# A change to a kernel

A Trainium2 kernel in Tile for eight cores. Each change is traced through the code before it is run; then its result is given, and at the end why.

## The inputs

From the reference program:

~~~python
D_MODEL = 1024
BATCH = 1
SEQ = 1024
DEPTH = 1
CHUNK = 64
LEFT_CHUNKS = 8
BAND = (LEFT_CHUNKS + 1) * CHUNK
ATT_HEADS = 8
ATT_HEAD_DIM = 64
ATT_WIDTH = ATT_HEADS * ATT_HEAD_DIM
MAX_REL = 128
LRU_WIDTH = D_MODEL
LRU_BLOCKS = 16
LRU_BLOCK = LRU_WIDTH // LRU_BLOCKS
CONV_WIDTH = 4
LRU_C = 8.0
D_FF = 2816
N_SUB = 3
EPS = 1e-6
PROJ_SIZES = (ATT_WIDTH, ATT_WIDTH, ATT_WIDTH, LRU_WIDTH, LRU_WIDTH, D_MODEL, D_MODEL)
PROJ_WIDTH = sum(PROJ_SIZES)
kernel_name = "hybrid_chunked_attn_rglru_macaron_block"
_drawn_inputs = setup_float32
def setup_float32(seed: int = 0) -> dict:
    key = jax.random.key(0)
    ks = jax.random.split(key, 24)
    L, D, F, W = DEPTH, D_MODEL, D_FF, LRU_WIDTH
    nrm = lambda k, shape, fan_in: jax.random.normal(k, shape, jnp.float32) * (fan_in ** -0.5)
    u = jax.random.uniform(ks[20], (L, W), jnp.float32, 0.9, 0.999)
    p = u ** (1.0 / LRU_C)
    lam = jnp.log(p) - jnp.log1p(-p)
    return {
        "x": jax.random.normal(ks[0], (BATCH, SEQ, D), jnp.float32),
        "c": jax.random.normal(ks[1], (BATCH, D), jnp.float32),
        "w_ada": nrm(ks[2], (L, D, N_SUB * 3 * D), D) * 0.5,
        "b_ada": 0.02 * jax.random.normal(ks[3], (L, N_SUB * 3 * D), jnp.float32),
        "norm_pre": 1.0 + 0.05 * jax.random.normal(ks[4], (L, N_SUB, D), jnp.float32),
        "norm_post": 1.0 + 0.05 * jax.random.normal(ks[5], (L, N_SUB, D), jnp.float32),
        "ffn1_w_gu": nrm(ks[6], (L, D, 2 * F), D),
        "ffn1_w_down": nrm(ks[7], (L, F, D), F),
        "w_in": nrm(ks[8], (L, D, PROJ_WIDTH), D),
        "rel_bias": 0.5 * jax.random.normal(ks[9], (L, ATT_HEADS, 2 * MAX_REL + 1), jnp.float32),
        "conv_w": nrm(ks[10], (L, CONV_WIDTH, W), CONV_WIDTH),
        "conv_b": 0.02 * jax.random.normal(ks[11], (L, W), jnp.float32),
        "lru_wa": nrm(ks[12], (L, LRU_BLOCKS, LRU_BLOCK, LRU_BLOCK), LRU_BLOCK),
        "lru_ba": 0.02 * jax.random.normal(ks[13], (L, W), jnp.float32),
        "lru_wx": nrm(ks[14], (L, LRU_BLOCKS, LRU_BLOCK, LRU_BLOCK), LRU_BLOCK),
        "lru_bx": 0.02 * jax.random.normal(ks[15], (L, W), jnp.float32),
        "lru_lambda": lam,
        "w_att_o": nrm(ks[16], (L, ATT_WIDTH, D), ATT_WIDTH),
        "w_rec_o": nrm(ks[17], (L, W, D), W),
        "w_out": nrm(ks[18], (L, D, D), D),
        "ffn2_w_gu": nrm(ks[19], (L, D, 2 * F), D),
        "ffn2_w_down": nrm(ks[21], (L, F, D), F),
    }
def setup_float32(seed=0):
    import zlib
    import numpy as np
    out = dict(_drawn_inputs(seed))
    spreads = {}
    factors = {'norm_post': 3.156, 'rel_bias': 3.193, 'conv_b': 3.043, 'lru_ba': 26.935, 'lru_bx': 8.0}
    for name, (base, spread) in spreads.items():
        noise = np.random.default_rng([zlib.crc32(name.encode()), seed]).standard_normal(out[name].shape)
        drawn = base * np.exp(spread * noise) if base else spread * noise
        out[name] = __import__('jax').numpy.asarray(drawn.astype(out[name].dtype))
    for name, factor in factors.items():
        out[name] = (out[name] * factor).astype(out[name].dtype)
    return out
def setup_inputs():
    return {k: jnp.asarray(v).astype(jnp.bfloat16) for k, v in setup_float32(0).items()}
~~~

## The kernel

This version passes the check below.

~~~python
import concourse.bass as bass
from concourse import mybir
from concourse.kernels.custom_comms.operand import DstId, get_peer_info, remote_transfer
from concourse.libnrt import PhysicalAddress, logical_to_physical_core_id
BF = mybir.dt.bfloat16
F32 = mybir.dt.float32
ACTF = mybir.ActivationFunctionType
ALU = mybir.AluOpType
AX = mybir.AxisListType
EIGHT = ("core_a", "core_b", "hbm")
D = 1024
DFF = 2816
FL = DFF // 8
EPS = 1e-6
NEG = -1.0e30
def input_shard_spec():
    return {
        "x": (None, EIGHT, None),
        "c": (None, EIGHT),
        "w_ada": (None, EIGHT, None),
        "rel_bias": (None, EIGHT, None),
        "conv_w": (None, None, EIGHT),
        "conv_b": (None, EIGHT),
        "lru_wa": (None, EIGHT, None, None),
        "lru_ba": (None, EIGHT),
        "lru_wx": (None, EIGHT, None, None),
        "lru_bx": (None, EIGHT),
        "lru_lambda": (None, EIGHT),
    }
def kernel(tc, ins, outs):
    nc = tc.nc
    out = outs[0]
    GROUP = [list(range(8))]
    pid = nc.sync.partition_id()
    from contextlib import ExitStack
    with ExitStack() as es:
        P = lambda name, bufs=1, **k: es.enter_context(tc.sbuf_pool(name=name, bufs=bufs, **k))
        dst = P("dst")
        cst = P("cst")
        wts = P("wts")
        reg = P("reg")
        work = P("work", 2)
        psum = es.enter_context(tc.psum_pool(name="mm", bufs=4))
        psum2 = es.enter_context(tc.psum_pool(name="mm2", bufs=2))
        es.enter_context(tc.manual_schedule(engines={mybir.EngineType.PE}))
        hta = dst.tile([128, 8, 8, 128], BF, name="hta")
        htb = dst.tile([128, 8, 8, 128], BF, name="htb")
        ract = dst.tile([128, 22, 128], BF, name="ract")
        rrec = dst.tile([128, 8, 128], BF, name="rrec")
        rg = dst.tile([128, 8, 256], BF, name="rg")
        ratt = dst.tile([128, 4, 128], BF, name="ratt")
        rmod0 = dst.tile([128, 8, 16], F32, name="rmod0")
        rmod1 = dst.tile([128, 8, 56], F32, name="rmod1")
        def after(dma, *insts):
            for i in insts:
                tc.add_manual_dep(dma.ins, i.ins.name, mybir.DependencyInfo(mybir.DependencyClass.Sync, mybir.DependencyReason.DATA),
                                  reason="load behind the exchange")
        def behind(inst, prev):
            tc.add_manual_dep(inst.ins, prev.ins.name, mybir.DependencyInfo(mybir.DependencyClass.NoSync, mybir.DependencyReason.DATA),
                              reason="issue order")
            return inst
        xb0 = cst.tile([128, 1024], BF, name="xb0")
        nc.sync.dma_start(out=xb0[:], in_=ins["x"][0])
        ccol = cst.tile([128, 1], BF, name="ccol")
        nc.sync.dma_start(out=ccol[:], in_=ins["c"][0].rearrange("(p o) -> p o", o=1))
        rb = cst.tile([1, 257], BF, name="rb")
        rflip = cst.tile([128, 2], BF, name="rflip")
        ada = wts.tile([128, 9216], BF, name="ada", tag="A")
        nc.sync.dma_start(out=ada[:, 0:2048], in_=ins["w_ada"][0][:, 0:2048])
        def load_gu(name):
            g = wts.tile([128, 8, FL], BF, name=name + "g", tag="wg")
            u = wts.tile([128, 8, FL], BF, name=name + "u", tag="wu")
            src = ins[name][0]
            d = nc.sync.dma_start(out=g[:], in_=src[:, bass.ds(pid * FL, FL)].rearrange("(k p) f -> p k f", p=128))
            second = lambda: nc.sync.dma_start(out=u[:], in_=src[:, bass.ds(pid * FL + DFF, FL)].rearrange("(k p) f -> p k f", p=128))
            return g, u, d, second
        wg1, wu1, _, load_u1 = load_gu("ffn1_w_gu")
        vrow = cst.tile([128, 128], BF, name="vrow")
        nc.sync.dma_start(out=vrow[0:72, :], in_=ins["b_ada"][0].rearrange("(j p) -> j p", p=128))
        nc.sync.dma_start(out=vrow[72:96, :], in_=ins["norm_pre"][0].rearrange("s (j p) -> (s j) p", p=128))
        nc.sync.dma_start(out=vrow[96:120, :], in_=ins["norm_post"][0].rearrange("s (j p) -> (s j) p", p=128))
        def load_down(name, *behind):
            t = reg.tile([128, 22, 1024], BF, name=name, offset=0)
            src = ins[name][0].rearrange("(R t q) d -> t R q d", t=22, q=16)
            for a in range(22):
                after(nc.sync.dma_start(out=t[:, a, :], in_=src[a]), *behind)
            return t
        vrow2 = cst.tile([8, 128], BF, name="vrow2")
        wina = wts.tile([128, 8, 384], BF, name="wina")
        winb = wts.tile([128, 8, 320], BF, name="winb")
        win = ins["w_in"][0]
        def load_win(dst_ap, base, n):
            d = nc.sync.dma_start(out=dst_ap, in_=win[:, bass.ds(pid * n + base, n)].rearrange("(k p) f -> p k f", p=128))
            after(d, lastac)
        def load_mixer():
            load_win(wina[:, :, 128:256], 1536, 128)
            load_win(wina[:, :, 0:64], 0, 64)
            load_win(wina[:, :, 64:128], 512, 64)
            load_win(wina[:, :, 256:384], 2560, 128)
            load_win(winb[:, :, 0:64], 1024, 64)
            load_win(winb[:, :, 64:192], 3584, 128)
            load_win(winb[:, :, 192:320], 4608, 128)
        ident = cst.tile([128, 128], BF, name="ident")
        anti = cst.tile([128, 128], BF, name="anti")
        halfi = cst.tile([128, 128], BF, name="halfi")
        ones = cst.tile([128, 128], BF, name="ones")
        nhalf = cst.tile([128, 1], F32, name="nhalf")
        warm = cst.tile([128, 1], F32, name="warm")
        nc.vector.memset(nhalf[:], -0.5)
        nc.scalar.activation(out=warm[:], in_=nhalf[:], func=ACTF.Silu)
        nc.vector.memset(ident[:], 0.0)
        nc.vector.memset(ones[:], 1.0)
        nc.vector.memset(anti[:], 0.0)
        nc.vector.memset(halfi[:], 0.0)
        for t, v, pat, base in ((ident, 1.0, -1, 0), (anti, 1.0, 1, -127), (halfi, 0.5, -1, 0)):
            nc.gpsimd.affine_select(out=t[:], in_=t[:], compare_op=ALU.not_equal, fill=v, base=base,
                                    pattern=[[pat, 128]], channel_multiplier=1)
        bh = cst.tile([128, 640], BF, name="bh")
        wab = cst.tile([128, 128], BF, name="wab")
        wxb = cst.tile([128, 128], BF, name="wxb")
        def load_small():
            nc.sync.dma_start(out=rflip[:], in_=ins["rel_bias"][0, 0, 0:256].rearrange("(a p) -> p a", p=128))
            nc.sync.dma_start(out=rb[:], in_=ins["rel_bias"][0])
            nc.sync.dma_start(out=vrow2[0:4, :], in_=ins["conv_w"][0])
            for i, n in enumerate(["conv_b", "lru_ba", "lru_bx", "lru_lambda"]):
                nc.sync.dma_start(out=vrow2[4 + i:5 + i, :], in_=ins[n][:, :])
            nc.gpsimd.memset(wab[:], 0.0)
            nc.gpsimd.memset(wxb[:], 0.0)
            for b in range(2):
                s = slice(64 * b, 64 * b + 64)
                nc.sync.dma_start(out=wab[s, s], in_=ins["lru_wa"][0, b])
                nc.sync.dma_start(out=wxb[s, s], in_=ins["lru_wx"][0, b])
        def position_bias():
            rrow = cst.tile([1, 768], BF, name="rrow")
            rr = nc.vector.tensor_copy(out=rrow[:, 0:512], in_=rb[:, 256:257].to_broadcast([1, 512]))
            behind(rr, last0[2])
            pfl = psum.tile([1, 256], F32, name="pfl", tag="mm")
            nc.tensor.matmul(pfl[:, 0:128], lhsT=rflip[:, 1:2], rhs=anti[:], start=True, stop=True)
            nc.tensor.matmul(pfl[:, 128:256], lhsT=rflip[:, 0:1], rhs=anti[:], start=True, stop=True)
            nc.vector.tensor_copy(out=rrow[:, 512:768], in_=pfl[:])
            rdram = nc.dram_tensor("rdram", [768], BF)
            nc.sync.dma_start(out=rdram[:].rearrange("(o n) -> o n", o=1), in_=rrow[:])
            hankel = bass.AP(tensor=rdram, offset=0, ap=[[1, 128], [1, 640]])
            nc.sync.dma_start(out=bh[:], in_=hankel)
        es.enter_context(tc.collective(
            replica_groups=GROUP,
            shared_outs=[hta[:], htb[:], ract[:], rrec[:], rg[:], ratt[:], rmod0[:], rmod1[:]],
            sems=28,
        ))
        cc = tc._current_collective
        semi = iter(cc.sems)
        def send(dst_ap, src_ap, acq, **kw):
            s = next(semi)
            inc = cc.remote_dma_broadcast_einops(dst_ap, src_ap, remote_sem=s, **kw)
            cc.wait_inc(s, inc, acquire=[acq])
        def rsqrt(ms):
            r = work.tile([128, 1], F32, name="rstd")
            nc.gpsimd.tensor_tensor(out=r[:], in0=ms, in1=nhalf[:], op=ALU.pow)
            return r
        PIECES = ((0, 1), (1, 3), (3, 6), (6, 8))
        def keep_warm(n):
            pw = psum2.tile([128, 512], F32, name="pw", tag="ps")
            for i in range(n):
                nc.tensor.matmul(pw[:], lhsT=ident[:], rhs=xb0[:, 0:512], start=True, stop=True)
        def transposes(srcs, scl, shf, hsrc, ht):
            last = []
            for n, (k0, k1) in enumerate(PIECES):
                pt = psum.tile([128, k1 - k0, 128], F32, name="ptn", tag="mm")
                for kk in range(k0, k1):
                    for i, (xs, dg) in enumerate(srcs):
                        nc.tensor.matmul(pt[:, kk - k0, :], lhsT=xs[:, kk * 128:(kk + 1) * 128], rhs=dg[:], start=(i == 0), stop=(i == len(srcs) - 1))
                if scl is None:
                    eng = nc.scalar.copy if n % 2 else nc.vector.tensor_copy
                    last.append(eng(out=hsrc[:, k0:k1, :], in_=pt[:]))
                else:
                    for kk in range(k0, k1):
                        o = hsrc[:, kk, :]
                        sc, sf = scl[:, kk:kk + 1], shf[:, kk:kk + 1]
                        if n % 2:
                            last.append(nc.scalar.activation(out=o, in_=pt[:, kk - k0, :], func=ACTF.Identity, scale=sc, bias=sf))
                        else:
                            last.append(nc.vector.tensor_scalar(out=o, in0=pt[:, kk - k0, :], scalar1=sc, scalar2=sf, op0=ALU.mult, op1=ALU.add))
                dv = ht[:, :, k0:k1, :]
                send(dv.rearrange("p r k t -> p r (k t)"), hsrc[:, k0:k1, :].rearrange("p k t -> p (k t)"), dv,
                     repeat="R p f -> S p R f")
            return last
        cact = cst.tile([128, 1], BF, name="cact")
        nc.scalar.activation(out=cact[:], in_=ccol[:], func=ACTF.Silu)
        hs0 = work.tile([128, 8, 128], BF, name="hs", tag="hs", bufs=1)
        junk = work.tile([128, 1024], BF, name="junk", tag="junk", bufs=1)
        ss0 = cst.tile([128, 1], F32, name="ss0")
        ss1 = cst.tile([128, 1], F32, name="ss1")
        nc.scalar.activation(out=junk[:, 0:512], in_=xb0[:, 0:512], func=ACTF.Square, accum_out=ss0[:])
        nc.vector.scalar_tensor_tensor(out=junk[:, 512:1024], in0=xb0[:, 512:1024], scalar=1.0, in1=xb0[:, 512:1024],
                                       op0=ALU.mult, op1=ALU.mult, accum_out=ss1[:])
        nc.vector.tensor_scalar_add(out=ss1[:], in0=ss1[:], scalar1=D * EPS)
        sxx = cst.tile([128, 1], F32, name="sxx0")
        nc.vector.tensor_scalar(out=sxx[:], in0=ss0[:], scalar1=ss1[:], scalar2=1.0 / D, op0=ALU.add, op1=ALU.mult)
        r0 = rsqrt(sxx[:])
        dg0 = work.tile([128, 128], BF, name="dgn")
        nc.vector.tensor_scalar_mul(out=dg0[:], in0=ident[:], scalar1=r0[:])
        def ada_piece(j0, j1, rm):
            n = j1 - j0
            pm = psum.tile([128, n], F32, name="pm", tag="mm")
            for j in range(n):
                nc.tensor.matmul(pm[:, j:j + 1], lhsT=ada[:, (j0 + j) * 128:(j0 + j + 1) * 128], rhs=cact[:], start=True, stop=True)
            sm = cst.tile([128, n], F32, name=f"sm{j0}")
            cp = nc.vector.tensor_copy(out=sm[:], in_=pm[:])
            send(rm[:], sm[:], rm[:], repeat="R p f -> S p R f")
            return cp
        smc = ada_piece(0, 16, rmod0)
        last0 = transposes([(xb0, dg0)], None, None, hs0, hta)
        after(load_u1(), *last0)
        mod = cst.tile([128, 72], F32, name="mod")
        scl0 = cst.tile([128, 8], F32, name="scl0")
        arrived = []
        def bulk1():
            d = nc.sync.dma_start(out=ada[:, 2048:9216], in_=ins["w_ada"][0][:, 2048:9216])
            after(d, *arrived)
            load_small()
            return load_down("ffn1_w_down", *arrived)
        wreco = wts.tile([128, 8, 1024], BF, name="wreco")
        watto = wts.tile([128, 4, 1024], BF, name="watto")
        pvec = psum.tile([128, 128], F32, name="pvec", tag="mm")
        nc.tensor.matmul(pvec[:, 0:120], lhsT=vrow[0:120, :], rhs=ident[0:120, 0:120], start=True, stop=True)
        vec = cst.tile([128, 128], F32, name="vec")
        nc.vector.tensor_copy(out=vec[:, 0:120], in_=pvec[:, 0:120])
        def mod_finish(j0, j1, rm):
            nc.vector.tensor_reduce(out=mod[:, j0:j1], in_=rm[:].rearrange("p r j -> p j r"), axis=AX.X, op=ALU.add)
            nc.vector.tensor_add(out=mod[:, j0:j1], in0=mod[:, j0:j1], in1=vec[:, j0:j1])
        scl = [scl0] + [cst.tile([128, 8], F32, name=f"scl{s}") for s in (1, 2)]
        gcol = [cst.tile([128, 8], F32, name=f"gcol{s}") for s in range(3)]
        grow = [cst.tile([128, 1024], BF, name=f"grow{s}") for s in range(3)]
        shf = [mod[:, 24 * s:24 * s + 8] for s in range(3)]
        def mk_scl(s):
            nc.vector.scalar_tensor_tensor(out=scl[s][:], in0=mod[:, 24 * s + 8:24 * s + 16], scalar=1.0,
                                           in1=vec[:, 72 + 8 * s:80 + 8 * s], op0=ALU.add, op1=ALU.mult)
        def mk_gate(s):
            nc.vector.scalar_tensor_tensor(out=gcol[s][:], in0=mod[:, 24 * s + 16:24 * s + 24], scalar=(0.5, 1.0, 0.5)[s],
                                           in1=vec[:, 96 + 8 * s:104 + 8 * s], op0=ALU.mult, op1=ALU.mult)
            dgg = work.tile([128, 8, 128], BF, name="dgg", tag="junk", bufs=1)
            nc.vector.tensor_tensor(out=dgg[:], in0=ident[:].unsqueeze(1).to_broadcast([128, 8, 128]),
                                    in1=gcol[s][:].unsqueeze(2).to_broadcast([128, 8, 128]), op=ALU.mult)
            pb = psum2.tile([128, 1024], F32, name="pb", tag="ps")
            for h in range(2):
                nc.tensor.matmul(pb[:, h * 512:(h + 1) * 512], lhsT=ones[:], rhs=dgg[:, 4 * h:4 * h + 4, :], start=True, stop=True)
            nc.scalar.copy(out=grow[s][:], in_=pb[:])
        mod_finish(0, 16, rmod0)
        mk_scl(0)
        for k in range(8):
                v = hta[:, :, k, :]
                i = nc.vector.tensor_scalar(out=v, in0=v, scalar1=scl[0][:, k:k + 1], scalar2=shf[0][:, k:k + 1], op0=ALU.mult, op1=ALU.add)
                if k == 0:
                    arrived.append(i)
        wd1 = bulk1()
        dcw = cst.tile([128, 4, 128], BF, name="dcw")
        hba = cst.tile([128, 2], F32, name="hba")
        sp = cst.tile([128, 1], F32, name="sp")
        ch = cst.tile([128, 1], F32, name="ch")
        nch = cst.tile([128, 1], F32, name="nch")
        def lru_vectors():
            pvec = psum.tile([128, 128], F32, name="pvec", tag="mm")
            nc.tensor.matmul(pvec[:, 0:8], lhsT=vrow2[:], rhs=ident[0:8, 0:8], start=True, stop=True)
            nc.vector.tensor_copy(out=vec[:, 120:128], in_=pvec[:, 0:8])
            for j in range(4):
                nc.vector.tensor_scalar_mul(out=dcw[:, j, :], in0=ident[:], scalar1=vec[:, 120 + j:121 + j])
            nc.vector.tensor_scalar_mul(out=hba[:], in0=vec[:, 125:127], scalar1=0.5)
            nc.scalar.activation(out=sp[:], in_=vec[:, 127:128], func=ACTF.Softplus, scale=-1.0)
            nc.vector.tensor_scalar_mul(out=ch[:], in0=sp[:], scalar1=-4.0)
            nc.vector.tensor_scalar_mul(out=nch[:], in0=sp[:], scalar1=2.0)
        TS = ((0, 8), (8, 16), (16, 22))
        def ffn_up(ht, wg, wu, hook=None, g_first=False):
            tiles = []
            def g_mm(i, ks):
                t0, t1 = TS[i]
                m = (t1 - t0) * 16
                if len(tiles) <= i:
                    tiles.append((m, [psum.tile([128, 512], F32, name="pg", tag="mm") for _ in range(2)]))
                for k in ks:
                    for h in range(2):
                        nc.tensor.matmul(tiles[i][1][h][0:m, :], lhsT=wg[:, k, t0 * 16:t1 * 16], rhs=ht[:, 4 * h:4 * h + 4, k, :], start=(k == 0), stop=(k == 7))
            def u_mm(i, ks, pu):
                t0, t1 = TS[i]
                m = (t1 - t0) * 16
                for k in ks:
                    for h in range(2):
                        nc.tensor.matmul(pu[0:m, h, :], lhsT=wu[:, k, t0 * 16:t1 * 16], rhs=ht[:, 4 * h:4 * h + 4, k, :], start=(k == 0), stop=(k == 7))
            if g_first:
                g_mm(0, range(8))
                g_mm(1, range(8))
            for i, (t0, t1) in enumerate(TS):
                if i == 2 and hook is not None:
                    hook()
                cs = slice(t0 * 16, t1 * 16)
                pu = psum2.tile([128, 2, 512], F32, name="pu", tag="ps")
                for k in range(8):
                    if not (g_first and i < 2):
                        g_mm(i, (k,))
                    u_mm(i, (k,), pu)
                m, pg = tiles[i]
                ac = work.tile([128, 1024], BF, name="ac")
                for h in range(2):
                    sg = work.tile([128, 512], BF, name="sg")
                    nc.scalar.activation(out=sg[0:m, :], in_=pg[h][0:m, :], func=ACTF.Silu)
                    la = nc.vector.tensor_tensor(out=ac[0:m, h * 512:(h + 1) * 512], in0=pu[0:m, h, :], in1=sg[0:m, :], op=ALU.mult)
                dv = ract[:, t0:t1, :]
                send(dv, ac[0:m].rearrange("p (s f) -> p s f", s=8), dv, rearrange="R (t q) S f -> S (R q) t f", sizes=dict(q=16))
            return la
        COLSF = (slice(0, 512), slice(512, 896), slice(896, 1024))
        COLSM = (slice(0, 512), slice(512, 768), slice(768, 1024))
        def out_tiles(cols):
            return [psum.tile([128, c.stop - c.start], F32, name="py", tag="mm") for c in cols]
        def ffn_down(wd, hook=None):
            py = out_tiles(COLSF)
            for i, (t0, t1, h) in enumerate(((0, 8, 0), (8, 16, 0), (0, 16, 1), (16, 22, 0), (16, 22, 1), (0, 22, 2))):
                for t in range(t0, t1):
                    nc.tensor.matmul(py[h][:], lhsT=ract[:, t, :], rhs=wd[:, t, COLSF[h]], start=(t == 0), stop=(t == 21))
                if hook is not None:
                    hook(i)
            return py
        def norm_chain(py, hcs, s, x_f, x_b, sxx, xname, final=False):
            ssy = work.tile([128, 3], F32, name="ssy", bufs=1)
            syy = work.tile([128, 3], F32, name="syy", bufs=1)
            sxy = work.tile([128, 3], F32, name="sxy", bufs=1)
            yg = work.tile([128, 1024], BF, name="yg", bufs=1)
            sy0 = work.tile([128, 1], F32, name="sy0", bufs=1)
            def sq_y(h):
                junk = work.tile([128, 512], BF, name="junka", tag="junka")
                nc.scalar.activation(out=junk[:, 0:py[h].shape[1]], in_=py[h][:], func=ACTF.Square, scale=1.0 / 32, accum_out=ssy[:, h:h + 1])
            def gated(h):
                return nc.vector.tensor_tensor(out=yg[:, hcs[h]], in0=py[h][:], in1=grow[s][:, hcs[h]], op=ALU.mult)
            def cross(h):
                junk = work.tile([128, 512], BF, name="junkv", tag="junkv")
                nc.vector.scalar_tensor_tensor(out=junk[:, 0:py[h].shape[1]], in0=yg[:, hcs[h]], scalar=2.0 / D, in1=x_b[:, hcs[h]],
                                               op0=ALU.mult, op1=ALU.mult, accum_out=sxy[:, h:h + 1])
            def sq_yg(h):
                junk = work.tile([128, 512], BF, name="junka", tag="junka")
                nc.scalar.activation(out=junk[:, 0:py[h].shape[1]], in_=yg[:, hcs[h]], func=ACTF.Square, scale=1.0 / 32, accum_out=syy[:, h:h + 1])
            sq_y(0)
            gated(0)
            nc.vector.tensor_scalar_add(out=sy0[:], in0=ssy[:, 0:1], scalar1=EPS)
            if not final:
                sq_yg(0)
                cross(0)
            sq_y(1)
            gated(1)
            nc.vector.tensor_add(out=sy0[:], in0=sy0[:], in1=ssy[:, 1:2])
            if not final:
                cross(1)
                nc.vector.tensor_add(out=sxy[:, 0:1], in0=sxy[:, 0:1], in1=sxy[:, 1:2])
            sq_y(2)
            ms = work.tile([128, 1], F32, name="ms")
            nc.vector.tensor_add(out=ms[:], in0=ssy[:, 2:3], in1=sy0[:])
            r = rsqrt(ms[:])
            gated(2)
            if not final:
                sq_yg(1)
                nc.vector.tensor_add(out=syy[:, 0:1], in0=syy[:, 0:1], in1=syy[:, 1:2])
                sq_yg(2)
                cross(2)
            if final:
                x3 = work.tile([128, 1024], BF, name=xname, tag="junk", bufs=1)
                for h in range(4):
                    hc = slice(h * 256, (h + 1) * 256)
                    nc.vector.scalar_tensor_tensor(out=x3[:, hc], in0=yg[:, hc], scalar=r[:], in1=x_f[:, hc], op0=ALU.mult, op1=ALU.add)
                return x3
            s2 = work.tile([128, 2], F32, name="s2", bufs=1)
            nc.vector.tensor_add(out=s2[:, 1:2], in0=sxy[:, 0:1], in1=sxy[:, 2:3])
            nc.vector.tensor_scalar(out=s2[:, 0:1], in0=syy[:, 0:1], scalar1=syy[:, 2:3], scalar2=r[:], op0=ALU.add, op1=ALU.mult)
            t1 = work.tile([128, 1], F32, name="t1", bufs=1)
            nc.vector.tensor_scalar(out=t1[:], in0=s2[:, 0:1], scalar1=s2[:, 1:2], scalar2=r[:], op0=ALU.add, op1=ALU.mult)
            sxn = cst.tile([128, 1], F32, name="sx" + xname)
            nc.vector.tensor_add(out=sxn[:], in0=t1[:], in1=sxx[:])
            r2 = rsqrt(sxn[:])
            dga = work.tile([128, 128], BF, name="dgna")
            dgb = work.tile([128, 128], BF, name="dgnb")
            nc.vector.tensor_scalar(out=dga[:], in0=ident[:], scalar1=r[:], scalar2=r2[:], op0=ALU.mult, op1=ALU.mult)
            nc.vector.tensor_scalar_mul(out=dgb[:], in0=ident[:], scalar1=r2[:])
            return yg, r, [(yg, dga), (x_b, dgb)], sxn
        def mod_rest():
            ada_piece(16, 72, rmod1)
            lru_vectors()
            position_bias()
        def gates(i):
            if i in (1, 2):
                mk_gate(i - 1)
        lastac = ffn_up(hta, wg1, wu1, mod_rest, g_first=True)
        load_mixer()
        after(nc.sync.dma_start(out=watto[:], in_=ins["w_att_o"][0].rearrange("(p t) d -> p t d", t=4)), lastac)
        mod_finish(16, 72, rmod1)
        mk_scl(1)
        mk_scl(2)
        py1 = ffn_down(wd1, gates)
        wout = wts.tile([128, 8, 1024], BF, name="wout", tag="A")
        yg1, rr1, srcs, sxx1 = norm_chain(py1, COLSF, 0, xb0, xb0, sxx, "x1")
        keep_warm(9)
        hs1 = work.tile([128, 8, 128], BF, name="hs", tag="hs", bufs=1)
        last1 = transposes(srcs, scl[1], shf[1], hs1, htb)
        x1 = cst.tile([128, 1024], F32, name="x1")
        after(nc.scalar.activation(out=warm[:], in_=nhalf[:], func=ACTF.Gelu_apprx_tanh), *last1)
        i = nc.vector.scalar_tensor_tensor(out=x1[:], in0=yg1[:], scalar=rr1[:], in1=xb0[:], op0=ALU.mult, op1=ALU.add)
        after(i, *last1)
        x1b = work.tile([128, 1024], BF, name="xbf", bufs=1)
        nc.vector.tensor_copy(out=x1b[:], in_=x1[:])
        wg2, wu2, d, load_u2 = load_gu("ffn2_w_gu")
        d = (d, load_u2())
        d = (nc.sync.dma_start(out=wreco[:], in_=ins["w_rec_o"][0].rearrange("(k p) d -> p k d", p=128)),) + d + (
            nc.sync.dma_start(out=wout[:], in_=ins["w_out"][0].rearrange("(k p) d -> p k d", p=128)),)
        for i in d:
            after(i, *last1)
        for r, c in ((slice(64, 128), slice(576, 640)), (slice(0, 64), slice(0, 64))):
            after(nc.vector.memset(bh[r, c], NEG), *last1)
        off = [0]
        def rt(shape, dt, name, nbuf=1):
            sz = 1
            for v in shape[1:]:
                sz *= v
            sz *= 4 if dt == F32 else 2
            sz = -(-sz // 32) * 32
            t = [reg.tile(shape, dt, name=f"{name}{i}", offset=off[0] + i * sz) for i in range(nbuf)]
            off[0] += sz * nbuf
            assert off[0] <= 22 * 2048, off[0]
            return t[0] if nbuf == 1 else t
        xrp = rt([128, 1028], BF, "xrp")
        xc = rt([128, 1024], BF, "xc")
        tr = rt([128, 1024], F32, "tr")
        aa = rt([128, 1024], F32, "aa")
        ti = rt([128, 1024], BF, "ti")
        sq = rt([128, 1024], BF, "sq")
        bb = rt([128, 1024], BF, "bb")
        gy = rt([128, 1024], BF, "gy")
        rec = rt([128, 1024], BF, "rec")
        qk = rt([128, 1024], BF, "qk")
        kp = rt([128, 1024], BF, "kp")
        vv = rt([128, 8, 128], BF, "vv")
        gs = rt([128, 8, 256], BF, "gs")
        ats = rt([64, 8, 128], BF, "ats")
        pe = rt([128, 640], BF, "pe", 3)
        pT = rt([128, 5, 128], BF, "pT", 2)
        after(nc.vector.memset(xrp[:, 0:4], 0.0), *last1)
        after(nc.vector.memset(kp[64:128, :], 0.0), *last1)
        after(nc.vector.memset(vv[:, :, 64:128], 0.0), *last1)
        keep_warm(4)
        pxr = [psum.tile([128, 512], F32, name="pxr", tag="mm") for _ in range(2)]
        pqk = [psum.tile([128, 512], F32, name="pqk", tag="mm") for _ in range(2)]
        pyr = psum2.tile([128, 2, 512], F32, name="pyr", tag="ps")
        for k in range(8):
            for lo, pp in ((128, (pxr[0][:], pxr[1][:])), (0, (pqk[0][:], pqk[1][:])), (256, (pyr[:, 0, :], pyr[:, 1, :]))):
                for h in range(2):
                    nc.tensor.matmul(pp[h], lhsT=wina[:, k, lo:lo + 128], rhs=htb[:, 4 * h:4 * h + 4, k, :], start=(k == 0), stop=(k == 7))
        nc.vector.tensor_copy(out=xrp[:, 4:516], in_=pxr[0][:])
        nc.scalar.copy(out=xrp[:, 516:1028], in_=pxr[1][:])
        for h in range(2):
            hs = slice(h * 512, (h + 1) * 512)
            nc.scalar.activation(out=qk[:, hs], in_=pqk[h][:], func=ACTF.Copy, scale=0.125)
            nc.vector.tensor_copy(out=kp[0:64, hs], in_=pqk[h][64:128, :])
        nc.scalar.activation(out=gy[:], in_=pyr[:].rearrange("p h f -> p (h f)"), func=ACTF.Gelu_apprx_tanh)
        def vproj(R):
            pv = psum.tile([128, 320], F32, name="pv", tag="mm")
            for k in range(8):
                nc.tensor.matmul(pv[:], lhsT=htb[:, R, k, :], rhs=winb[:, k, :], start=(k == 0), stop=(k == 7))
            nc.vector.tensor_copy(out=vv[:, R, 0:64], in_=pv[:, 0:64].rearrange("p (q t) -> p t q", t=4))
            return nc.scalar.activation(out=gs[:, R, :], in_=pv[:, 64:320], func=ACTF.Tanh, scale=0.5)
        span = lambda R: (max(0, R - 4), R + 1 - max(0, R - 4))
        def scores(R):
            b0, nb = span(R)
            nk = nb * 128
            j0 = (b0 - (R - 4)) * 128
            ps = psum2.tile([128, 640], F32, name="ps", tag="ps")
            for a, b in ((0, min(nk, 512)), (512, nk)):
                if b <= a:
                    continue
                nc.tensor.matmul(ps[:, a:b], lhsT=qk[:, R * 128:(R + 1) * 128], rhs=kp[:, b0 * 128 + a:b0 * 128 + b], start=True, stop=False)
                nc.tensor.matmul(ps[:, a:b], lhsT=anti[:], rhs=bh[:, j0 + a:j0 + b], start=False, stop=True)
            nm = work.tile([128, 1], F32, name="nm")
            nc.vector.reduce_max(out=nm[:], in_=ps[:, 0:nk], axis=AX.X, negate=True)
            su = work.tile([128, 1], F32, name="su")
            ex = nc.scalar.activation(out=pe[R % 3][:, 0:nk], in_=ps[:, 0:nk], func=ACTF.Exp, bias=nm[:], accum_out=su[:])
            ri = work.tile([128, 1], F32, name="ri")
            nc.vector.reciprocal(out=ri[:], in_=su[:])
            dg = work.tile([128, 128], BF, name="dga", bufs=3)
            nc.vector.tensor_scalar_mul(out=dg[:], in0=ident[:], scalar1=ri[:])
            return dg, su, ex
        def ptrans(R, dg):
            b0, nb = span(R)
            for a, b in ((0, min(nb, 4)), (4, nb)):
                if b <= a:
                    continue
                ptp = psum.tile([128, 4, 128], F32, name="ptp", tag="mm")
                for kb in range(a, b):
                    nc.tensor.matmul(ptp[:, kb - a, :], lhsT=pe[R % 3][:, kb * 128:(kb + 1) * 128], rhs=dg[:], start=True, stop=True)
                if a == 0:
                    tail = nc.scalar.copy(out=pT[R % 2][:, a:b, :], in_=ptp[:, 0:b - a, :])
                else:
                    nc.vector.tensor_copy(out=pT[R % 2][:, a:b, :], in_=ptp[:, 0:b - a, :])
            return tail
        def pvmul(R):
            b0, nb = span(R)
            po = psum.tile([128, 128], F32, name="po", tag="mm")
            for kb in range(nb):
                nc.tensor.matmul(po[:], lhsT=vv[:, b0 + kb, :], rhs=pT[R % 2][:, kb, :], start=(kb == 0), stop=(kb == nb - 1))
            nc.vector.tensor_copy(out=ats[:, R, :], in_=po[0:64, :])
        vproj(0)
        for h in range(2):
            pc = psum.tile([128, 512], F32, name="pc", tag="mm")
            for j in range(4):
                nc.tensor.matmul(pc[:], lhsT=dcw[:, j, :], rhs=xrp[:, h * 512 + 1 + j:h * 512 + 513 + j], start=(j == 0), stop=(j == 3))
            nc.vector.tensor_scalar_add(out=xc[:, h * 512:(h + 1) * 512], in0=pc[:], scalar1=vec[:, 124:125])
        dgs = {}
        def gate_mm(h):
            hs = slice(h * 512, (h + 1) * 512)
            for w, o, b in ((wab, tr, 0), (wxb, ti, 1)):
                pr = psum.tile([128, 512], F32, name="pr", tag="mm")
                nc.tensor.matmul(pr[:], lhsT=w[:], rhs=xc[:, hs], start=True, stop=True)
                nc.scalar.activation(out=o[:, hs], in_=pr[:], func=ACTF.Tanh, scale=0.5, bias=hba[:, b:b + 1])
        dgs[0], _, ex0 = scores(0)
        gate_mm(0)
        t1 = vproj(1)
        gate_mm(1)
        dgs[1], _, ex1 = scores(1)
        for h in range(2):
            hs = slice(h * 512, (h + 1) * 512)
            nc.scalar.activation(out=bb[:, hs], in_=tr[:, hs], func=ACTF.Tanh, scale=nch[:], bias=nch[:])
        root = behind(nc.scalar.activation(out=sq[:], in_=bb[:], func=ACTF.Sqrt, scale=0.25), t1)
        pre = behind(nc.scalar.activation(out=warm[:], in_=nhalf[:], func=ACTF.Exp), root)
        behind(ex0, pre)
        behind(ex1, pre)
        for R in (2, 3, 4, 5):
            behind(vproj(R), ex1)
        for h in range(2):
            hs = slice(h * 512, (h + 1) * 512)
            behind(nc.scalar.activation(out=aa[:, hs], in_=tr[:, hs], func=ACTF.Exp, scale=ch[:], bias=ch[:]), ex1)
            nc.vector.scalar_tensor_tensor(out=xc[:, hs], in0=ti[:, hs], scalar=1.0, in1=xc[:, hs], op0=ALU.add, op1=ALU.mult)
            nc.gpsimd.tensor_tensor(out=xc[:, hs], in0=xc[:, hs], in1=sq[:, hs], op=ALU.mult)
        for R in range(8):
            if R + 2 < 8:
                dgs[R + 2], su7, _ = scores(R + 2)
            tail = ptrans(R, dgs[R])
            if R < 2:
                hs = slice(R * 512, (R + 1) * 512)
                nc.vector.scalar_tensor_tensor(out=bb[:, hs], in0=aa[:, hs], scalar=1.0, in1=xc[:, hs], op0=ALU.add, op1=ALU.mult)
                nc.vector.tensor_tensor_scan(out=tr[:, hs], data0=aa[:, hs], data1=bb[:, hs], initial=tr[:, 511:512] if R else 0.0, op0=ALU.mult, op1=ALU.add)
                nc.gpsimd.tensor_tensor(out=rec[:, hs], in0=tr[:, hs], in1=gy[:, hs], op=ALU.mult)
            if R == 2:
                send(rrec[:], rec[:].rearrange("p (s f) -> p s f", s=8), rrec[:], rearrange="R p S f -> S p R f")
            if R + 6 < 8:
                vproj(R + 6)
            if R == 3:
                send(rg[:], gs[:], rg[:], rearrange="R p S f -> S p R f")
            if R >= 1:
                pvmul(R - 1)
        pvmul(7)
        send(ratt[:], ats[:], ratt[:], rearrange="R (t q) S f -> S (R q) t f", sizes=dict(q=16))
        behind(nc.scalar.activation(out=warm[:], in_=nhalf[:], func=ACTF.Silu), tail)
        prec = psum2.tile([128, 2, 512], F32, name="prec", tag="ps")
        m12 = [work.tile([128, 1024], BF, name=f"m{i}", bufs=1) for i in range(2)]
        for h in range(2):
            for k in range(8):
                nc.tensor.matmul(prec[:, h, :], lhsT=rrec[:, k, :], rhs=wreco[:, k, h * 512:(h + 1) * 512], start=(k == 0), stop=(k == 7))
        g4 = lambda ap: ap.rearrange("p (r f) -> p r f", r=4)
        for h in range(2):
            nc.vector.scalar_tensor_tensor(out=g4(m12[0][:, h * 512:(h + 1) * 512]), in0=rg[:, 4 * h:4 * h + 4, 128:256], scalar=1.0,
                                           in1=g4(prec[:, h, :]), op0=ALU.add, op1=ALU.mult)
        mgT = work.tile([128, 8, 128], BF, name="mgT", bufs=1)
        for h in range(2):
            pa = psum.tile([128, 512], F32, name="pa", tag="mm")
            for t in range(4):
                nc.tensor.matmul(pa[:], lhsT=ratt[:, t, :], rhs=watto[:, t, h * 512:(h + 1) * 512], start=(t == 0), stop=(t == 3))
            nc.vector.scalar_tensor_tensor(out=g4(m12[1][:, h * 512:(h + 1) * 512]), in0=rg[:, 4 * h:4 * h + 4, 0:128], scalar=1.0,
                                           in1=g4(pa[:]), op0=ALU.add, op1=ALU.mult)
        for h in range(2):
            pt = psum.tile([128, 4, 128], F32, name="ptm", tag="mm")
            for k in range(4):
                kk = 4 * h + k
                for i in range(2):
                    nc.tensor.matmul(pt[:, k, :], lhsT=m12[i][:, kk * 128:(kk + 1) * 128], rhs=halfi[:], start=(i == 0), stop=(i == 1))
            nc.vector.tensor_copy(out=mgT[:, 4 * h:4 * h + 2, :], in_=pt[:, 0:2, :])
            nc.scalar.copy(out=mgT[:, 4 * h + 2:4 * h + 4, :], in_=pt[:, 2:4, :])
        py2 = out_tiles(COLSM)
        for h in range(3):
            for k in range(8):
                nc.tensor.matmul(py2[h][:], lhsT=mgT[:, k, :], rhs=wout[:, k, COLSM[h]], start=(k == 0), stop=(k == 7))
        yg2, rr2, srcs, sxx2 = norm_chain(py2, COLSM, 1, x1, x1b, sxx1, "x2")
        keep_warm(9)
        hs2 = work.tile([128, 8, 128], BF, name="hs", tag="hs", bufs=1)
        last2 = transposes(srcs, scl[2], shf[2], hs2, hta)
        x2 = cst.tile([128, 1024], F32, name="x2")
        after(nc.vector.scalar_tensor_tensor(out=x2[:], in0=yg2[:], scalar=rr2[:], in1=x1[:], op0=ALU.mult, op1=ALU.add), *last2)
        wd2 = load_down("ffn2_w_down", *last2)
        keep_warm(4)
        ffn_up(hta, wg2, wu2)
        py3 = ffn_down(wd2, lambda i: mk_gate(2) if i == 1 else None)
        x3 = norm_chain(py3, COLSF, 2, x2, None, None, "x3", final=True)
        nc.sync.dma_start(out=out[0, 0:128, :], in_=x3[:])
        ov = out[0].rearrange("(r p) d -> p r d", p=128)
        o3 = [htb[:, 2 * h:2 * h + 2].rearrange("p r k t -> p (r k t)").rearrange("p (r f) -> p r f", r=8) for h in range(4)]
        osem = [next(semi) for _ in range(4)]
        for arm in tc.SwitchCoreId([mybir.EngineType.Pool], n=512):
            rank = arm.logical % 8
            root = PhysicalAddress.from_phys(logical_to_physical_core_id(arm.logical - rank, arm.node_id_4), node_id=arm.node_id_4)
            for h in range(4 if rank else 0):
                cc.remote_dma_fused([remote_transfer(
                    dst_ids=[DstId(rid=root.rid, pnc=root.pnc)], dma_engine_mask=get_peer_info(arm.pa, root).peer_dma_mask,
                    remote_sem=osem[h].sem, src=x3[:, h * 256:(h + 1) * 256], dst=o3[h][:, rank, :])])
            if rank == 0:
                peers = [PhysicalAddress.from_phys(logical_to_physical_core_id(arm.logical + r, arm.node_id_4), node_id=arm.node_id_4) for r in range(1, 8)]
                inc = sum(bin(get_peer_info(p, root).peer_dma_mask).count("1") for p in peers)
                for h in range(4):
                    cc.wait_inc(osem[h], inc, acquire=[o3[h]])
        for h in range(4):
            nc.sync.dma_start(out=ov[:, 1:8, h * 256:(h + 1) * 256], in_=o3[h][:, 1:8])
~~~

## The check

Each version is built for the chip and then run in the instruction-level simulator with its race detector on. The run must end, and the outputs must be finite and agree with the reference within bounds. A version can fail by a data race, a semaphore race, a deadlock, NaN or inf, wrong values, a read of memory that it has not written, or a refusal by the build. The simulator fills memory that was never written with NaN and refuses most reads of bytes that still belong to an earlier tile. Tile gives a tile its slot at its first write; tiles of one tag take their slots in the order in which the code first writes them, while other ready work may be reordered; a deadlock over slots is found when the kernel is built. The race detector takes semaphore waits and drains, with what follows from them, as order. Queue order serves between TensorE's matmuls and transposes, except in the row-tile case below; on another engine it does not order a compute instruction's write after an earlier compute instruction's read, whatever the distance. It also counts as data races, when nothing orders them, two engines on one PSUM bank and 32-partition quadrant, reads included; two matmuls from different row tiles of one tiling mode into one bank and quadrant; and two Pool instructions in which different Q7 cores both read or both write the same 16 partitions, the cores being counted from each operand's start partition. A wait on an engine's compute instruction covers its earlier compute instructions. Most reads of SBUF or PSUM bytes last written under another tensor's name are refused, padding included.

## Change 1, to the kernel above

~~~diff
--- before.py
+++ after.py
@@ -324,58 +324,64 @@
             sxy = work.tile([128, 3], F32, name="sxy", bufs=1)
             yg = work.tile([128, 1024], BF, name="yg", bufs=1)
             sy0 = work.tile([128, 1], F32, name="sy0", bufs=1)
-            def sq_y(h):
+            w = lambda h: hcs[h].stop - hcs[h].start
+            dve, act = [], []
+            def run(seq, inst):
+                if seq:
+                    behind(inst, seq[-1])
+                seq.append(inst)
+            def square(dst_t, src, h):
                 junk = work.tile([128, 512], BF, name="junka", tag="junka")
-                nc.scalar.activation(out=junk[:, 0:py[h].shape[1]], in_=py[h][:], func=ACTF.Square, scale=1.0 / 32, accum_out=ssy[:, h:h + 1])
+                run(act, nc.scalar.activation(out=junk[:, 0:w(h)], in_=src, func=ACTF.Square, scale=1.0 / 32, accum_out=dst_t[:, h:h + 1]))
             def gated(h):
-                return nc.vector.tensor_tensor(out=yg[:, hcs[h]], in0=py[h][:], in1=grow[s][:, hcs[h]], op=ALU.mult)
+                run(dve, nc.vector.tensor_tensor(out=yg[:, hcs[h]], in0=py[h][:], in1=grow[s][:, hcs[h]], op=ALU.mult))
             def cross(h):
                 junk = work.tile([128, 512], BF, name="junkv", tag="junkv")
-                nc.vector.scalar_tensor_tensor(out=junk[:, 0:py[h].shape[1]], in0=yg[:, hcs[h]], scalar=2.0 / D, in1=x_b[:, hcs[h]],
-                                               op0=ALU.mult, op1=ALU.mult, accum_out=sxy[:, h:h + 1])
-            def sq_yg(h):
-                junk = work.tile([128, 512], BF, name="junka", tag="junka")
-                nc.scalar.activation(out=junk[:, 0:py[h].shape[1]], in_=yg[:, hcs[h]], func=ACTF.Square, scale=1.0 / 32, accum_out=syy[:, h:h + 1])
-            sq_y(0)
+                run(dve, nc.vector.scalar_tensor_tensor(out=junk[:, 0:w(h)], in0=yg[:, hcs[h]], scalar=2.0 / D, in1=x_b[:, hcs[h]],
+                                                        op0=ALU.mult, op1=ALU.mult, accum_out=sxy[:, h:h + 1]))
+            add = lambda o, i0, i1: run(dve, nc.vector.tensor_add(out=o, in0=i0, in1=i1))
+            ms = work.tile([128, 1], F32, name="ms")
+            for h in range(3):
+                square(ssy, py[h][:], h)
+                if h < 2 and not final:
+                    square(syy, yg[:, hcs[h]], h) if h == 0 and hcs is COLSF else None
+            if not final:
+                for h in range(3):
+                    if not (h == 0 and hcs is COLSF):
+                        square(syy, yg[:, hcs[h]], h)
             gated(0)
-            nc.vector.tensor_scalar_add(out=sy0[:], in0=ssy[:, 0:1], scalar1=EPS)
-            if not final:
-                sq_yg(0)
+            run(dve, nc.vector.tensor_scalar_add(out=sy0[:], in0=ssy[:, 0:1], scalar1=EPS))
+            if not final and hcs is COLSF:
                 cross(0)
-            sq_y(1)
             gated(1)
-            nc.vector.tensor_add(out=sy0[:], in0=sy0[:], in1=ssy[:, 1:2])
-            if not final:
-                cross(1)
-                nc.vector.tensor_add(out=sxy[:, 0:1], in0=sxy[:, 0:1], in1=sxy[:, 1:2])
-            sq_y(2)
-            ms = work.tile([128, 1], F32, name="ms")
-            nc.vector.tensor_add(out=ms[:], in0=ssy[:, 2:3], in1=sy0[:])
+            if not final and hcs is not COLSF:
+                cross(0)
+            add(sy0[:], sy0[:], ssy[:, 1:2])
+            add(ms[:], sy0[:], ssy[:, 2:3])
             r = rsqrt(ms[:])
             gated(2)
             if not final:
-                sq_yg(1)
-                nc.vector.tensor_add(out=syy[:, 0:1], in0=syy[:, 0:1], in1=syy[:, 1:2])
-                sq_yg(2)
+                cross(1)
                 cross(2)
+                add(sxy[:, 0:1], sxy[:, 0:1], sxy[:, 1:2])
+                add(syy[:, 0:1], syy[:, 0:1], syy[:, 1:2])
+                add(sxy[:, 0:1], sxy[:, 0:1], sxy[:, 2:3])
+                add(syy[:, 0:1], syy[:, 0:1], syy[:, 2:3])
             if final:
                 x3 = work.tile([128, 1024], BF, name=xname, tag="junk", bufs=1)
                 for h in range(4):
                     hc = slice(h * 256, (h + 1) * 256)
                     nc.vector.scalar_tensor_tensor(out=x3[:, hc], in0=yg[:, hc], scalar=r[:], in1=x_f[:, hc], op0=ALU.mult, op1=ALU.add)
                 return x3
-            s2 = work.tile([128, 2], F32, name="s2", bufs=1)
-            nc.vector.tensor_add(out=s2[:, 1:2], in0=sxy[:, 0:1], in1=sxy[:, 2:3])
-            nc.vector.tensor_scalar(out=s2[:, 0:1], in0=syy[:, 0:1], scalar1=syy[:, 2:3], scalar2=r[:], op0=ALU.add, op1=ALU.mult)
             t1 = work.tile([128, 1], F32, name="t1", bufs=1)
-            nc.vector.tensor_scalar(out=t1[:], in0=s2[:, 0:1], scalar1=s2[:, 1:2], scalar2=r[:], op0=ALU.add, op1=ALU.mult)
+            nc.vector.tensor_scalar(out=t1[:], in0=syy[:, 0:1], scalar1=r[:], scalar2=sxy[:, 0:1], op0=ALU.mult, op1=ALU.add)
             sxn = cst.tile([128, 1], F32, name="sx" + xname)
-            nc.vector.tensor_add(out=sxn[:], in0=t1[:], in1=sxx[:])
+            nc.vector.tensor_scalar(out=sxn[:], in0=t1[:], scalar1=r[:], scalar2=sxx[:], op0=ALU.mult, op1=ALU.add)
             r2 = rsqrt(sxn[:])
             dga = work.tile([128, 128], BF, name="dgna")
             dgb = work.tile([128, 128], BF, name="dgnb")
             nc.vector.tensor_scalar(out=dga[:], in0=ident[:], scalar1=r[:], scalar2=r2[:], op0=ALU.mult, op1=ALU.mult)
-            nc.vector.tensor_scalar_mul(out=dgb[:], in0=ident[:], scalar1=r2[:])
+            nc.scalar.activation(out=dgb[:], in_=ident[:], func=ACTF.Copy, scale=r2[:])
             return yg, r, [(yg, dga), (x_b, dgb)], sxn
         def mod_rest():
             ada_piece(16, 72, rmod1)
@@ -393,7 +399,7 @@
         py1 = ffn_down(wd1, gates)
         wout = wts.tile([128, 8, 1024], BF, name="wout", tag="A")
         yg1, rr1, srcs, sxx1 = norm_chain(py1, COLSF, 0, xb0, xb0, sxx, "x1")
-        keep_warm(9)
+        keep_warm(12)
         hs1 = work.tile([128, 8, 128], BF, name="hs", tag="hs", bufs=1)
         last1 = transposes(srcs, scl[1], shf[1], hs1, htb)
         x1 = cst.tile([128, 1024], F32, name="x1")
@@ -440,7 +446,7 @@
         after(nc.vector.memset(xrp[:, 0:4], 0.0), *last1)
         after(nc.vector.memset(kp[64:128, :], 0.0), *last1)
         after(nc.vector.memset(vv[:, :, 64:128], 0.0), *last1)
-        keep_warm(4)
+        keep_warm(8)
         pxr = [psum.tile([128, 512], F32, name="pxr", tag="mm") for _ in range(2)]
         pqk = [psum.tile([128, 512], F32, name="pqk", tag="mm") for _ in range(2)]
         pyr = psum2.tile([128, 2, 512], F32, name="pyr", tag="ps")
@@ -581,13 +587,13 @@
             for k in range(8):
                 nc.tensor.matmul(py2[h][:], lhsT=mgT[:, k, :], rhs=wout[:, k, COLSM[h]], start=(k == 0), stop=(k == 7))
         yg2, rr2, srcs, sxx2 = norm_chain(py2, COLSM, 1, x1, x1b, sxx1, "x2")
-        keep_warm(9)
+        keep_warm(12)
         hs2 = work.tile([128, 8, 128], BF, name="hs", tag="hs", bufs=1)
         last2 = transposes(srcs, scl[2], shf[2], hs2, hta)
         x2 = cst.tile([128, 1024], F32, name="x2")
         after(nc.vector.scalar_tensor_tensor(out=x2[:], in0=yg2[:], scalar=rr2[:], in1=x1[:], op0=ALU.mult, op1=ALU.add), *last2)
         wd2 = load_down("ffn2_w_down", *last2)
-        keep_warm(4)
+        keep_warm(8)
         ffn_up(hta, wg2, wu2)
         py3 = ffn_down(wd2, lambda i: mk_gate(2) if i == 1 else None)
         x3 = norm_chain(py3, COLSF, 2, x2, None, None, "x3", final=True)
~~~

### Trace

**Step 1. The hunks in order.**
- Hunk 1, inside `norm_chain`: `sq_y` and `sq_yg` merge into `square(dst_t, src, h)`. `run` adds NoSync issue edges within two lists, `act` and `dve`. All `square` calls now stand before the first `gated`. `s2` goes, and the sums over `sxy`, `syy`, `t1` and `sxn` are rewritten. `dgb` moves from VectorE to ScalarE. Buffers touched: `ssy`, `syy`, `sxy`, `yg`, `sy0`, `ms`, `t1`, tags `junka` and `junkv`, and the banks of `py`.
- Hunks 2 to 5: `keep_warm` goes 9 to 12, 4 to 8, 9 to 12, 4 to 8. Tag `ps` of `psum2`, TensorE only.

**Step 2. Trace order of the first call.** The call is `norm_chain(py1, COLSF, 0, xb0, xb0, sxx, "x1")`, so `final` is False and `hcs is COLSF` is True. The loop by hand:
- h=0: `square(ssy, py[0][:], 0)` reads columns 0:512 of PSUM and writes `ssy[:, 0:1]`. Then `square(syy, yg[:, hcs[h]], h) if h == 0 and hcs is COLSF` emits an ACTIVATE whose input is `yg[:, 0:512]`.
- h=1: `square(ssy, py[1][:], 1)`, width 384. The inner expression gives None.
- h=2: `square(ssy, py[2][:], 2)`, width 128.
- Second loop: h=0 is skipped, h=1 reads `yg[:, 512:896]`, h=2 reads `yg[:, 896:1024]`.

Only then comes `gated(0)`, the first instruction anywhere that writes this `yg`. `gated(1)` and `gated(2)` follow it.

**Step 3. Does anything move the producer ahead of those reads?** `yg = work.tile([128, 1024], BF, name="yg", bufs=1)` creates the tile and writes nothing. The writer is `gated`, by `out=yg[:, hcs[h]]`; no memset, copy or DMA names `yg` before it. Dependencies are recorded per instruction as it is traced. A read traced before the write therefore gives the write a write-after-read edge on the read, and gives the read no edge on the write. The hoped-for order, square after gating, is the reverse of the one recorded.

**Step 4. Could the `run` edges repair it?** `run(act, ...)` links only ScalarE instructions to each other, and `run(dve, ...)` only VectorE ones. `behind` uses `DependencyClass.NoSync`, and the lists never cross. The ScalarE chain is ssy0, syy0, ssy1, ssy2, syy1, syy2. The VectorE chain starts at `gated(0)`, which by step 3 must wait for syy0. No edge leads from `gated` to any square of `yg`, so the question stays open against the code.

**Step 5. What syy0 finds.** In the first call the tag `yg` has never been used, so its 2048 bytes per partition have had no writer under this name. The ACTIVATE reads NaN fill or bytes belonging to something else. Either is a read without a written source. Were the read let through, `syy` would hold bad values, which pass into `t1`, `sxn`, `r2`, `dga` and the sent `hs1`. That is later than the read itself.

**Step 6. Could the build stop earlier?** The slot is given at the first write. The squares read a tile whose first write is traced afterwards and waits on them. If a reader had to wait for a slot, that would be a cycle. The printed code does not show how the builder treats such a reader, so this remains a side possibility. There is no cycle among the data edges: ScalarE needs only `py` and `yg` as they stand, and VectorE follows.

**Step 7. The second call, COLSM.** `hcs is COLSF` is False, so the first loop emits only the three ssy squares. The second loop emits squares of `yg[:, 0:512]`, `[:, 512:768]` and `[:, 768:1024]`, all before `gated(0)`. This is a new `yg` tile in the same single slot. The last reader of the former one is the `x1` update with `in0=yg1[:]`. The same fault occurs on all three pieces.

**Step 8. The final call.** `final=True` skips every square of `yg`, every `cross` and the sxy and syy sums. `syy`, `sxy` and `t1` stay unread. `ms` comes from `sy0 + ssy[:, 2:3]`, with EPS added once. This call closes well.

**Step 9. The arithmetic.** Before: `t1 = (S*r + X)*r` and `sxn = t1 + sxx`. Now: `t1 = S*r + X` and `sxn = t1*r + sxx`, the same value. S collects `syy` columns 0, 1, 2 by two adds, and X collects `sxy` columns 0, 1, 2 likewise. `cross(0)` appears once in either branch, after `gated(0)`, and `cross(1)` and `cross(2)` follow their gates. The sums are sound apart from the contents of `syy`.

**Step 10. `dgb` on ScalarE.** `scale=r2[:]` is a [128, 1] SBUF pointer, which the Trainium skill's ScalarE page lists as a legal scale operand. `r2` is written by Pool before it is read, with an edge recorded in the right direction. Copy sits in every table set.

**Step 11. PSUM sharing.** `square` on ScalarE and `gated` on VectorE both read the bank of `py[h]`. The Trainium skill's PSUM page counts two readers of one bank and quadrant as a collision. Both accesses lie within one tensor, so Tile's same-bank serialization orders them. `gated(0)` comes after ssy0 in the recorded order, and nothing makes a square wait for a gate.

**Step 12. `junka` and `keep_warm`.** `junka` has two slots and its writers are all on ScalarE in chain order, with no readers to wait for. The extra `keep_warm` matmuls write `pw` repeatedly on TensorE with `start=True` at the same array position, so queue order serves and only time is added.

**Step 13. Weighing.** One fault is certain on every schedule: the first `square(syy, yg[:, hcs[h]], h)` is recorded before any write of `yg`, and the recorded edges keep it so. NaN further on would be its consequence. A refusal or a slot cycle in the build is possible but not shown by the printed lines. The forecast is a failure by a read of `yg` bytes that were never written.

Verdict before the run: it reads memory that it has not written, or goes out of bounds (chance of passing: 2 in 100).

### Result

The version read memory that it had not written, or went out of bounds.

~~~text
concourse.bass_interp.WorkerFailure: Worker process crashed during simulation: 3 (exit code 1), 4 (exit code 1), 5 (exit code 1), 8 (exit code 1)
Worker 3 raised RuntimeError: Attempt to read data for sbuf tensor yg_613 (id: 79) accessed memory that's uninitialized
(The other workers' errors are in this exception's `raised`, and on stderr.)
~~~

## Trying a fix

Step 3 found this fault: the `yg_613` that worker 3 read uninitialized is the `yg` of step 5, squared on ScalarE before `gated` writes it. All three squares in both non-final calls need tracing after their gates, with the `act` and `dve` orders kept.

~~~diff
--- before.py
+++ after.py
@@ -342,13 +342,10 @@
             add = lambda o, i0, i1: run(dve, nc.vector.tensor_add(out=o, in0=i0, in1=i1))
             ms = work.tile([128, 1], F32, name="ms")
-            for h in range(3):
+            square(ssy, py[0][:], 0)
+            gated(0)
+            if not final and hcs is COLSF:
+                square(syy, yg[:, hcs[0]], 0)
+            for h in (1, 2):
                 square(ssy, py[h][:], h)
-                if h < 2 and not final:
-                    square(syy, yg[:, hcs[h]], h) if h == 0 and hcs is COLSF else None
-            if not final:
-                for h in range(3):
-                    if not (h == 0 and hcs is COLSF):
-                        square(syy, yg[:, hcs[h]], h)
-            gated(0)
             run(dve, nc.vector.tensor_scalar_add(out=sy0[:], in0=ssy[:, 0:1], scalar1=EPS))
             if not final and hcs is COLSF:
@@ -362,4 +359,7 @@
             gated(2)
             if not final:
+                for h in range(3):
+                    if h or hcs is not COLSF:
+                        square(syy, yg[:, hcs[h]], h)
                 cross(1)
                 cross(2)
~~~

Every square of `yg` now follows its `gated`, and every sum follows the squares it reads. The issue chains keep the order of the change on each engine, and all edges run forward in the code, so no cycle arises. No tile or byte is added. What remains is a second fault hidden behind the first, in `dgb` on ScalarE or in the longer `keep_warm` runs; a pass is likely. Chance of passing: 88 in 100.

The patched version passed the check.

The pass confirms that the read of `yg` is cured in both non-final calls, and it leaves no second fault in `dgb` or the longer `keep_warm` runs. The patched version was not run on a chip. The patch adds no edge beyond the true dependencies and gives up only the tracing of squares ahead of the gates, which was the fault: both issue chains keep their order. The four `keep_warm` counts ran together with the rest, so no run proves them alone.

## Why change 1 failed

The rule that decides is the order in which the code records instructions: a read takes a data edge on a write only if that write is traced before it, and the check refuses most reads of unwritten bytes, ScalarE's squares of `yg` included. The original kernel was protected by `gated(0)` before `sq_yg(0)`, `gated(1)` before `sq_yg(1)` and `gated(2)` before `sq_yg(2)`.

A chip would be expected to give wrong values (not run): the square sums leftover SBUF bytes into `syy`, and from there into `sxn`, `r2` and the sent activations.

The trace in hindsight. The forecast was right. Steps 2 and 3 decided it, and step 4 closed the escape through `run`. Step 1 miscounts: the diff has four hunks, not five, and the last one holds two of the four `keep_warm` changes; nothing else rests on that count.

Step 6 left open how the builder treats a reader traced before the first write. The result settles it: the build finished and the simulator met the read. Step 5's doubt between NaN fill and another tile's bytes is settled as "uninitialized". Step 7's second-call fault was not reached; the patched version lacks it, because its squares of `yg` follow the gates for COLSM too.

To carry over. When a change moves or regroups instructions, check for each moved read that the instruction writing its tile is still traced before it; issue-order edges kept within one engine do not restore a lost read-after-write edge between two engines.
